# A change to a kernel

A Trainium2 kernel in Tile. Each change is traced through the code before it is run; then its result is given, and at the end why.

## The inputs

From the reference program:

~~~python
D_MODEL = 1024
BATCH = 1
SEQ = 512
DEPTH = 2
D_MIX = D_MODEL
MLA_HEADS = 8
QK_NOPE_DIM = 64
QK_ROPE_DIM = 32
V_HEAD_DIM = 64
Q_LORA_RANK = 256
KV_LORA_RANK = 128
MLA_WIDTH = MLA_HEADS * V_HEAD_DIM
ROPE_THETA = 10000.0
Q_BLOCK = 128
SSM_WIDTH = D_MIX - MLA_WIDTH
SSM_GROUP = 16
SSM_GROUPS = SSM_WIDTH // SSM_GROUP
SSM_STATE = 64
DT_MIN = 0.001
DT_MAX = 0.1
IN_WIDTH = Q_LORA_RANK + KV_LORA_RANK + QK_ROPE_DIM + SSM_WIDTH
MEM_LEN = 256
X_HEADS = 4
X_HEAD_DIM = D_MODEL // X_HEADS
D_FF = -(-8 * D_MODEL // (3 * 256)) * 256
EPS = 1e-6
kernel_name = 'hybrid_mla_s5_memory_decoder'
~~~

The reference program's inputs, by name, type and shape:

~~~text
x: float32 [1, 512, 1024]
mem: float32 [1, 256, 1024]
positions: int32 [1, 512]
norm_mix_g: float32 [2, 1024]
w_in: float32 [2, 1024, 928]
q_norm_g: float32 [2, 256]
w_uq: float32 [2, 256, 768]
kv_norm_g: float32 [2, 128]
w_ukv: float32 [2, 128, 1024]
ssm_lambda_re: float32 [2, 32, 64]
ssm_lambda_im: float32 [2, 32, 64]
ssm_log_dt: float32 [2, 32]
ssm_b_re: float32 [2, 32, 64, 16]
ssm_b_im: float32 [2, 32, 64, 16]
ssm_c_re: float32 [2, 32, 16, 64]
ssm_c_im: float32 [2, 32, 16, 64]
ssm_d: float32 [2, 512]
ssm_w_glu: float32 [2, 512, 512]
ssm_b_glu: float32 [2, 512]
attn_out_g: float32 [2, 512]
ssm_out_g: float32 [2, 512]
w_out: float32 [2, 1024, 1024]
norm_x_g: float32 [2, 1024]
mem_norm_g: float32 [2, 1024]
w_xq: float32 [2, 1024, 1024]
w_xkv: float32 [2, 1024, 2048]
w_xo: float32 [2, 1024, 1024]
norm_ffn_g: float32 [2, 1024]
w_gate: float32 [2, 1024, 2816]
w_up: float32 [2, 1024, 2816]
w_down: float32 [2, 2816, 1024]
final_norm_g: float32 [1024]
~~~

## The kernel

This version passes the check below. Parts that the changes do not touch are left out, as marked.

~~~python
import math
from contextlib import ExitStack
import numpy as np
import concourse.bass as bass
import concourse.tile as tile
from concourse import mybir
from concourse._compat import with_exitstack
F32 = mybir.dt.float32
F32R = mybir.dt.float32r
I32 = mybir.dt.int32
AF = mybir.ActivationFunctionType
ALU = mybir.AluOpType
PSUM = bass.MemoryType.PSUM
DRAM = bass.MemoryType.DRAM
DM, S, L, MEM = 1024, 512, 2, 256
H, NOPE, ROPE, VD = 8, 64, 32, 64
QR, KVR = 256, 128
G, GC, ST = 32, 16, 64
DFF = 2816
NFF = DFF // 128
XH, XD = 4, 256
EPS = 1e-6
THETA = 10000.0
T = 8
NJ = S // T
KT = DM // 128
COLS = {}
# ... lines 28 to 32 left out
NCOL = _c
CID, CMASK, CE, CE16, CROPE = 0, 128, 256, 384, 400
NCONST = 404
MAGIC = 12582912.0
TWO_PI = 2.0 * math.pi
PI_A = 6.28125
PI_B = float(np.float32(np.floor((TWO_PI - PI_A) * 2.0 ** 21) / 2.0 ** 21))
PI_C = TWO_PI - PI_A - PI_B
PI_LIM = 3.1415925
FF_CHUNKS = ((0, 8), (8, 7), (15, 7))
# ... lines 43 to 46 left out
def lay_out(v):
# ... lines 48 to 51 left out
    out["pos"] = np.tile(v["positions"].reshape(1, S), (128, 1))
# ... lines 53 to 87 left out
    out["w_cq"] = np.stack([blocks(wi[l][:, :QR]) for l in range(L)])
    uq = v["w_uq"].reshape(L, QR, H, NOPE + ROPE)
    heads = []
    for h in range(H):
        n, x = uq[:, :, h, :NOPE], uq[:, :, h, NOPE:]
        xs = np.concatenate([x[:, :, 16:], x[:, :, :16]], axis=2)
        heads.append(np.concatenate([n, x, xs] if h % 2 == 0 else [x, xs, n], axis=2))
    uq = np.concatenate(heads, axis=2)
    uqb = np.stack([blocks(uq[l]) for l in range(L)])
    out["w_uq"] = uqb.reshape(L, 4, 2, 128, 256).transpose(0, 1, 3, 2, 4).reshape(L, 4, 128, 512)
    ukv = v["w_ukv"].reshape(L, KVR, H, NOPE + VD)
    out["w_ukv"] = np.concatenate([ukv[..., :NOPE].reshape(L, KVR, H * NOPE),
# ... lines 100 to 104 left out
    out["w_xk"] = np.stack([blocks(v["w_xkv"][l][:, :DM]) for l in range(L)])
    xv = v["w_xkv"][:, :, DM:].reshape(L, 4, 2, 128, 2, 512)
    out["w_xv"] = xv.transpose(0, 4, 1, 3, 2, 5).reshape(L, 8, 128, 1024)
    out["w_xo"] = np.stack([blocks(v["w_xo"][l]) for l in range(L)])
    out["w_gate"] = np.stack([blocks(v["w_gate"][l]) for l in range(L)])
    out["w_up"] = np.stack([blocks(v["w_up"][l]) for l in range(L)])
    for i, (k0, nk) in enumerate(FF_CHUNKS):
        out[f"w_down{i}"] = np.stack([blocks(v["w_down"][l][k0 * 128:(k0 + nk) * 128]) for l in range(L)])
    return {k: np.ascontiguousarray(a) for k, a in out.items()}
class Trunk:
    def __init__(self, ctx, tc, A, out, depth=L, dbg=None):
        self.tc, self.nc, self.A, self.out, self.dbg = tc, tc.nc, A, out, dbg or {}
        self.sb = ctx.enter_context(tc.tile_pool(name="sb", bufs=1))
        self.ps = ctx.enter_context(tc.tile_pool(name="ps", bufs=1, space=PSUM))
        self.dr = ctx.enter_context(tc.tile_pool(name="dr", bufs=1, space=DRAM))
        self.depth = depth
        self.n = 0
    BUFS = {"raw": 2, "whi": 2, "wlo": 2, "hi": 20, "lo": 20, "tmp": 5, "tmps": 2, "R": 4, "s5b": 6, "s5w": 3, "P": 2,
            "mm": 4, "s": 2, "t": 2, "sm": 8, "stat": 4, "sc": 3}
    def t(self, shape, tag, dtype=F32, name=None):
        self.n += 1
        return self.sb.tile(list(shape), dtype, tag=tag, name=name or f"{tag}{self.n}", bufs=self.BUFS.get(tag, 1))
    def p(self, tag):
        self.n += 1
        return self.ps.tile([128, 512], F32, tag=tag, name=f"{tag}{self.n}", bufs=self.BUFS[tag])
    def dram(self, shape, name):
        return self.dr.tile(list(shape), F32, tag=name, name=name)
    def load_w(self, ap):
        nc, width = self.nc, ap.shape[-1]
        raw = self.t([128, 1024], "raw")
        hi = self.t([128, 1024], "whi", F32R)
        lo = self.t([128, 1024], "wlo", F32R)
        raw, hi, lo = raw[:, :width], hi[:, :width], lo[:, :width]
        nc.sync.dma_start(raw, ap)
        nc.scalar.activation(hi, raw, AF.Copy)
        nc.vector.tensor_tensor(lo, raw, hi.bitcast(F32), ALU.subtract)
        return hi, lo
    def mm3(self, ps, pairs):
        n = len(pairs)
        for i, ((wh, wl), (xh, xl)) in enumerate(pairs):
            self.nc.tensor.matmul(ps, wh, xh, start=i == 0, stop=False)
            self.nc.tensor.matmul(ps, wh, xl, start=False, stop=False)
            last = self.nc.tensor.matmul(ps, wl, xh, start=False, stop=i == n - 1)
        return last
    def after(self, ins, dep):
        if dep is not None:
            self.tc.add_manual_dep(ins.ins, dep.ins.name,
                                   mybir.DependencyInfo(mybir.DependencyClass.NoSync, mybir.DependencyReason.DATA),
                                   reason="order")
        return ins
    def slot(self):
        return self.t([128, 512], "hi", F32R), self.t([128, 512], "lo", F32R)
    def split(self, src, scale=None, out=None, lo_eng=None, dep=None):
        nc = self.nc
        eng = lo_eng or nc.vector
        hi, lo = out or self.slot()
        if scale is None:
            a = nc.scalar.activation(hi, src, AF.Copy)
            b = eng.tensor_tensor(lo, src, hi.bitcast(F32), ALU.subtract)
        else:
            a = nc.scalar.activation(hi, src, AF.Copy, scale=scale)
            b = eng.scalar_tensor_tensor(lo, src, scale, hi.bitcast(F32), ALU.mult, ALU.subtract)
        self.after(a, dep)
        self.after(b, dep)
        return hi, lo
    def load_w_slots(self, ap):
        raw = self.t([128, 1024], "raw")
        width = ap.shape[-1]
        self.nc.sync.dma_start(raw[:, :width], ap)
        return [self.split(raw[:, c:c + 512]) for c in range(0, width, 512)]
    def stats(self, tiles, dim, add_eng=None, tag="tmp"):
# ... lines 176 to 186 left out
        ps = self.p("t")
        for b in range(nb):
            nc.tensor.matmul(ps[:, b:b + 1], acc[:, b * 128:(b + 1) * 128], self.ones[:, 0:1], start=True, stop=True)
        ms = self.t([128, 4], "stat")[:, :nb]
# ... lines 191 to 198 left out
        R = self.t([128, 512], "R")[:, :n]
# ... lines 200 to 202 left out
        nc, A = self.nc, self.A
# ... lines 204 to 211 left out
        self.ident = c[:, CID:CID + 128]
# ... lines 213 to 218 left out
        self.identr = self.t([128, 128], "identr", F32R)
        nc.scalar.activation(self.identr, self.ident, AF.Copy)
        self.maskr = self.t([128, 128], "maskr", F32R)
        nc.scalar.activation(self.maskr, c[:, CMASK:CMASK + 128], AF.Copy)
    def rope_tables(self):
        nc, c = self.nc, self.c
        pos = self.t([128, 512], "tmps", I32)
        nc.sync.dma_start(pos, self.A["pos"])
        w = self.t([128, 4, 512], "s5b")
        posf, ang, k, r = (w[:, i] for i in range(4))
        nc.vector.tensor_copy(posf, pos)
        nc.vector.tensor_scalar(ang, posf, c[:, CROPE:CROPE + 1], None, ALU.mult)
        self.reduce(ang, k, r)
        nc.vector.scalar_tensor_tensor(ang, r, -1.0, r, ALU.mult, ALU.max)
        nc.vector.tensor_scalar(ang, ang, c[:, CROPE + 1:CROPE + 2], c[:, CROPE + 3:CROPE + 4], ALU.mult, ALU.add)
        nc.vector.scalar_tensor_tensor(ang, r, c[:, CROPE + 2:CROPE + 3], ang, ALU.mult, ALU.add)
        self.base = []
        for r0 in (64, 0):
            b = self.t([128, 512], f"base{r0}")
            nc.vector.memset(b[64 - r0:128 - r0], 1.0)
            nc.scalar.activation(b[r0:r0 + 64], ang[r0:r0 + 64], AF.Sin)
            self.base.append(b)
    def load_h(self, src, split=False):
        self.hs = []
        for b in range(2):
# ... lines 244 to 259 left out
    def mem_stats(self):
        nc = self.nc
        acc = self.t([128, 512], "tmps")[:, :MEM]
        for k in range(KT):
            if k % 2 == 0:
                mem = self.t([128, 2, MEM], "tmps")
                nc.sync.dma_start(mem, self.A["memT"][k:k + 2].rearrange("k p m -> p k m"))
            if k == 0:
                nc.scalar.activation(acc, mem[:, 0, :], AF.Square)
            else:
                sq = mem[:, k % 2, :]
                nc.scalar.activation(sq, sq, AF.Square)
                nc.gpsimd.tensor_tensor(acc, acc, sq, ALU.add)
        ps = self.p("t")
        for b in range(2):
            nc.tensor.matmul(ps[:, b:b + 1], acc[:, b * 128:(b + 1) * 128], self.ones[:, 0:1], start=True, stop=True)
        ms = self.t([128, 4], "stat")[:, :2]
        nc.vector.tensor_scalar(ms, ps[:, :2], 1.0 / DM, EPS, ALU.mult, ALU.add)
        self.mcol = self.t([128, 2], "mcol")
        nc.gpsimd.tensor_tensor(self.mcol, ms, self.mhalf[:, :2], ALU.pow)
        dg = self.t([128, 4, 128], "tmps")[:, :2]
        nc.vector.tensor_tensor(dg, self.ident.unsqueeze(1).to_broadcast([128, 2, 128]),
                                self.mcol.unsqueeze(2).to_broadcast([128, 2, 128]), ALU.mult)
        ps2 = self.p("t")[:, :MEM]
        nc.tensor.matmul(ps2, self.ones, dg.rearrange("p a b -> p (a b)"), start=True, stop=True)
        self.mR = self.t([128, MEM], "mR")
        nc.scalar.activation(self.mR, ps2, AF.Copy)
    def s5_params(self, l):
        nc, V, P = self.nc, self.nc.vector, self.nc.gpsimd
        slot = self.t([128, 2048], "s5b")
# ... lines 290 to 306 left out
        k, r, ab, sn, cs = sl(), sl(), sl(), sl(), sl()
# ... lines 308 to 313 left out
        Q = slot2[:, :960].rearrange("p (q w) -> p q w", q=4)
# ... lines 315 to 374 left out
        for q in range(4):
            qs = slice(4 * q, 4 * q + 4)
            for ri in range(2):
                E = V if ri == 0 else P
# ... lines 379 to 392 left out
        for q in range(4):
            qs = slice(4 * q, 4 * q + 4)
            cas = []
            for ri in range(2):
                E = V if ri == 0 else P
# ... lines 398 to 421 left out
        self.s5 = (dBT, dCA, dQ, sa)
    def bmul(self, E, out, pw, lo, m, x, qs):
        E.tensor_tensor(out, pw[:, lo:lo + m, qs].rearrange("p t q -> p q t").unsqueeze(3).to_broadcast([128, 4, m, 16]),
                        x[:, qs, :].unsqueeze(2).to_broadcast([128, 4, m, 16]), ALU.mult)
    def g(self, l, name, k):
        o, w = COLS[name]
        return self.gn[:, l, o + k:o + k + 1]
    def normed(self, l, name):
        hs = self.hs
        _, R = self.stats(hs, DM)
        return [self.split(hs[k], self.g(l, name, k)) for k in range(KT)], R
    def mm_block(self, ap, X, ps, m=128):
        hi, lo = self.load_w(ap)
        self.mm3(ps, [((hi[:, k * m:(k + 1) * m], lo[:, k * m:(k + 1) * m]), X[k]) for k in range(len(X))])
    def in_proj(self, l):
        nc, A = self.nc, self.A
        X, R = self.normed(l, "mix")
# ... lines 439 to 452 left out
    def in_proj2(self, l, X, R):
        nc, A = self.nc, self.A
        ps = self.p("mm")
        self.mm_block(A["w_ckv"][l, 0], X, ps)
        ckv = self.t([128, 512], "tmp")
        nc.vector.tensor_tensor(ckv, ps, R, ALU.mult)
        self.kvcol, self.kvR = self.stats([ckv], KVR)
        self.ckv = self.split(ckv, self.g(l, "kv", 0))
        ps = self.p("mm")[:64]
        self.mm_block(A["w_kr"][l, 0], X, ps, 64)
        kr = self.t([128, 512], "tmp")[:64]
        nc.vector.tensor_tensor(kr, ps, R[:64], ALU.mult)
        nc.vector.tensor_tensor(kr, kr, self.base[1][:64], ALU.mult)
        ps = self.p("t")
        nc.tensor.matmul(ps, self.c[:64, CE:CE + 128], kr, start=True, stop=True)
        self.krot = self.t([128, 512], "tmp")
        nc.scalar.activation(self.krot, ps, AF.Copy)
        cqs = []
        self.cq = []
        for m in range(2):
            ps = self.p("mm")
            self.mm_block(A["w_cq"][l, m], X, ps)
            cq = self.t([128, 512], "tmp")
            nc.vector.tensor_tensor(cq, ps, R, ALU.mult)
            cqs.append(cq)
            self.cq.append(self.split(cq, self.g(l, "q", m)))
        _, Rq = self.stats(cqs, QR, add_eng=nc.vector)
        self.Rq = []
        for par in range(2):
            r = self.t([128, 512], "R")
            nc.vector.scalar_tensor_tensor(r, Rq, (NOPE + ROPE) ** -0.5, self.base[par], ALU.mult, ALU.mult)
            self.Rq.append(r)
    def mla_prep(self, l):
        nc, A = self.nc, self.A
        krh, krl = self.split(self.krot)
        wk, wv = self.load_w_slots(A["w_ukv"][l])
        vs = []
        for tb in range(4):
            ps = self.p("mm")
            ts = slice(tb * 128, (tb + 1) * 128)
            self.mm3(ps, [((self.ckv[0][:, ts], self.ckv[1][:, ts]), wv)])
            vs.append(self.split(ps, self.kvcol[:, tb:tb + 1]))
        a_all = self.t([128, 4, 512], "s5b")
        a_out = [a_all[:, k] for k in range(4)]
        self.mla_state = (krh, krl, wk, vs, a_out)
        return a_out
    def mla_head(self, l, hd):
        nc, A = self.nc, self.A
        krh, krl, wk, vs, a_out = self.mla_state
        pair, par = hd // 2, hd % 2
        if par == 0:
            (self.wq,) = self.load_w_slots(A["w_uq"][l, pair])
            ps = self.p("mm")
            cs = slice(pair * 128, (pair + 1) * 128)
            self.mm3(ps, [((wk[0][:, cs], wk[1][:, cs]), self.ckv)])
            self.kf = self.t([128, 512], "tmp")
            nc.vector.tensor_tensor(self.kf, ps, self.kvR, ALU.mult)
        wq, kf = self.wq, self.kf
        if True:
            if True:
                dep = None
                nr = slice(64 * par, 64 * par + 64)
                rr = slice(64 - 64 * par, 128 - 64 * par)
                kh, kl = self.slot()
                self.split(kf[nr], out=(kh[nr], kl[nr]), lo_eng=nc.gpsimd, dep=dep)
                self.after(nc.gpsimd.tensor_copy(kh[rr], krh[rr].bitcast(F32)), dep)
                self.after(nc.gpsimd.tensor_copy(kl[rr], krl[rr].bitcast(F32)), dep)
                ps = self.p("mm")
                o = par * 256
                self.mm3(ps, [((wq[0][:, o + k * 128:o + (k + 1) * 128], wq[1][:, o + k * 128:o + (k + 1) * 128]),
                               self.cq[k]) for k in range(2)])
                qf = self.t([128, 512], "tmp")
                nc.vector.tensor_tensor(qf, ps, self.Rq[par], ALU.mult)
                qh, ql = self.split(qf, lo_eng=nc.gpsimd, dep=dep)
                def score(ps, i):
                    n = 128 * (i + 1)
                    qs = slice(i * 128, n)
                    nc.tensor.matmul(ps, qh[:, qs], kh[:, :n], start=True, stop=False)
                    nc.tensor.matmul(ps, qh[:, qs], kl[:, :n], start=False, stop=False)
                    nc.tensor.matmul(ps, ql[:, qs], kh[:, :n], start=False, stop=False)
                    nc.tensor.matmul(ps[:, qs], self.identr, self.maskr, start=False, stop=True)
                po = self.p("mm")
                m0, m1 = (hd * 64, hd * 64 + 64) if par == 0 else (pair * 128, pair * 128 + 128)
                pov = po[:m1 - m0]
                for I in range(2):
                    i0, i1 = 2 * I, 2 * I + 1
                    if I == 0:
                        ps = self.p("s")
                        sc = [ps[:, 0:128], ps[:, 128:384]]
                    else:
                        sc = [self.p("s")[:, :384], self.p("s")]
                    score(sc[0], i0)
                    score(sc[1], i1)
                    p = [self.softmax(x) for x in sc]
                    for b in range(I + 1):
                        pt = self.p("t")
                        blk = [(2 * b, 0), (2 * b, 1), (2 * b + 1, 0), (2 * b + 1, 1)]
                        if b == I:
                            blk.pop(2)
                        n = 128 * len(blk)
                        for x, (kb, ii) in enumerate(blk):
                            nc.tensor.transpose(pt[:, x * 128:(x + 1) * 128], p[ii][:, kb * 128:(kb + 1) * 128],
                                                self.ident)
                        T_ = self.slot()
                        self.split(pt[:, :n], out=(T_[0][:, :n], T_[1][:, :n]))
                        for kk in range(2):
                            kb = 2 * b + kk
                            o = pov[:, (2 * I + (kb == i1)) * 128:(2 * I + 2) * 128]
                            vh, vl = (v[:, m0:m1] for v in vs[kb])
                            ph, pl = (x[:, kk * 256:min(n, kk * 256 + 256)] for x in T_)
                            nc.tensor.matmul(o, vh, ph, start=kb == 0, stop=False)
                            nc.tensor.matmul(o, vh, pl, start=False, stop=False)
                            last = nc.tensor.matmul(o, vl, ph, start=False, stop=kb == i1)
                a = a_out[pair]
                if par == 0:
                    nc.scalar.activation(a[0:64], po[0:64], AF.Copy)
                else:
                    nc.vector.tensor_copy(a[64:128], po[64:128])
    def softmax(self, ps):
        nc = self.nc
        n = ps.shape[-1]
        st = self.t([128, 4], "sm")
        nc.vector.tensor_reduce(st[:, 0:1], ps, mybir.AxisListType.X, ALU.max, negate=True)
        p = self.t([128, 512], "P")[:, :n]
        nc.scalar.activation(p, ps, AF.Exp, bias=st[:, 0:1], accum_out=st[:, 1:2])
        nc.vector.reciprocal(st[:, 2:3], st[:, 1:2])
        nc.vector.tensor_scalar(p, p, st[:, 2:3], None, ALU.mult)
        return p
    def s5_v(self, l):
        nc = self.nc
        dBT = self.s5[0]
        X = self.t([128, 2, 16, 8, 8], "s5b")
        Xf = X.rearrange("p r q a b -> p r q (a b)")
        for hf in range(2):
            for ri in range(2):
                ps = self.p("s")
                for qq in range(2):
                    q = hf * 2 + qq
                    w = self.t([128, 512], "s5w")
                    nc.sync.dma_start(w, dBT[ri, q])
                    for i in range(4):
                        for g2 in range(2):
                            nc.tensor.matmul(ps[g2 * 64:g2 * 64 + 64, (qq * 4 + i) * 64:(qq * 4 + i + 1) * 64],
                                             w[:, i * 128 + g2 * 64:i * 128 + g2 * 64 + 64],
                                             self.U2[:, (q * 4 + i) * 2 + g2, :], start=True, stop=True)
                nc.scalar.activation(Xf[:, ri, hf * 8:hf * 8 + 8], ps.rearrange("p (q j) -> p q j", j=64), AF.Copy)
        self.X = X
    def s5_scan(self, l):
        nc, V, P = self.nc, self.nc.vector, self.nc.gpsimd
        sa, X = self.s5[3], self.X
        Are, Aim = sa[:, 0], sa[:, 1]
        nAim = self.t([128, 9, 16], "nAim")
        V.tensor_scalar(nAim, Aim, -1.0, None, ALU.mult)
        def step(dst, src, k, nj):
            t1 = self.t([128, 2, 16, 8], "sc")[:, :, :, :nj]
            t2 = self.t([128, 2, 16, 8], "sc")[:, :, :, :nj]
            def c(x):
                return x[:, k].unsqueeze(2).to_broadcast([128, 16, nj])
            for ri in range(2):
                V.tensor_tensor(t1[:, ri], src[:, ri], c(Are), ALU.mult)
            V.tensor_tensor(t2[:, 0], src[:, 1], c(nAim), ALU.mult)
            V.tensor_tensor(t2[:, 1], src[:, 0], c(Aim), ALU.mult)
            V.tensor_tensor(t1, t1, t2, ALU.add)
            V.tensor_tensor(dst, dst, t1, ALU.add)
        for i in range(1, 8):
            step(X[:, :, :, :, i], X[:, :, :, :, i - 1], 1, 8)
        Sj = self.t([128, 2, 16, 8], "Sj")
        V.memset(Sj[:, :, :, 0:1], 0.0)
        V.tensor_copy(Sj[:, :, :, 1:8], X[:, :, :, 0:7, 7])
        for J in range(1, 7):
            step(Sj[:, :, :, J + 1:J + 2], Sj[:, :, :, J:J + 1], 8, 1)
        W = self.t([128, 2, 16, 8, 8], "s5b")
        def ab(x, ps):
            return x[:, 0:8, ps].rearrange("p i q -> p q i").unsqueeze(2).to_broadcast([128, 8, 8, 8])
        def sb(x):
            return x.unsqueeze(3).to_broadcast([128, 8, 8, 8])
        for hf in range(2):
            hs = slice(hf * 8, hf * 8 + 8)
            for ri, (c2, E) in enumerate(((nAim, V), (Aim, P))):
                t2 = self.t([128, 8, 8, 8], "tmps")
                E.tensor_tensor(W[:, ri, hs], ab(Are, hs), sb(Sj[:, ri, hs]), ALU.mult)
                E.tensor_tensor(t2, ab(c2, hs), sb(Sj[:, 1 - ri, hs]), ALU.mult)
                E.tensor_tensor(W[:, ri, hs], W[:, ri, hs], t2, ALU.add)
                E.tensor_tensor(W[:, ri, hs, :, 1:8], W[:, ri, hs, :, 1:8], X[:, ri, hs, :, 0:7], ALU.add)
        self.W = W.rearrange("p r q a b -> p r q (a b)")
    def s5_m0(self, l):
# ... lines 639 to 641 left out
        self.m0 = []
        for hf in range(2):
# ... lines 644 to 646 left out
            self.m0.append(m0)
    def s5_y(self, l):
        nc = self.nc
        dBT, dCA, dQ, sa = self.s5
        y = self.t([128, 32, 64], "s5b")
        dy = [self.dram([128, 16, 64], f"dy{l}_{i}") for i in range(2)]
        yv = y.rearrange("p (q g) j -> p q g j", g=2)
        for half in range(2):
            pss = [self.p("s") for _ in range(2)]
            for qq in range(2):
                q = half * 2 + qq
                ca = []
                for ri in range(2):
                    w = self.t([128, 512], "s5w")
                    nc.sync.dma_start(w, dCA[ri, q])
                    ca.append(w)
                if True:
                    for i in range(4):
                        o = [ps[:, (qq * 4 + i) * 64:(qq * 4 + i + 1) * 64] for ps in pss]
                        for ri in range(2):
                            for g2 in range(2):
                                rr = slice(g2 * 64, g2 * 64 + 64)
                                nc.tensor.matmul(o[g2], ca[ri][rr, i * 128:(i + 1) * 128],
                                                 self.W[rr, ri, q * 4 + i, :], start=ri == 0, stop=False)
                        for g2 in range(2):
                            gi = i * 2 + g2
                            nc.tensor.matmul(o[g2], self.m0[half][:, qq * 8 + gi, :], self.U2[:, q * 8 + gi, :],
                                             start=False, stop=True)
            for g2 in range(2):
                nc.scalar.activation(yv[:, half * 8:half * 8 + 8, g2, :],
                                     pss[g2].rearrange("p (q j) -> p q j", j=64), AF.Copy)
            gs = slice(half * 16, half * 16 + 16)
            nc.sync.dma_start(dy[half], y[:, gs])
            if half == 0:
                yS = self.t([128, 4, 8, 64], "s5b")
            for g8 in range(8):
                nc.sync.dma_start(yS[g8 * 16:(g8 + 1) * 16, half * 2:half * 2 + 2],
                                  dy[half].rearrange("(s c) (t g) j -> g c t s j", c=16, g=8)[g8])
        self.yS = yS
    def s5_gelu(self, l):
        nc, yS = self.nc, self.yS
        Gs = []
        for k in range(4):
            gl = self.t([128, 512], "tmps")
            nc.scalar.activation(gl, yS[:, k].rearrange("p s j -> p (s j)"), AF.Gelu_apprx_tanh)
            Gs.append(self.split(gl))
        self.Gs = Gs
    def s5_glu(self, l):
        nc, yS, Gs = self.nc, self.yS, self.Gs
        so_all = self.t([128, 4, 512], "s5b")
        s_out = [so_all[:, k] for k in range(4)]
        for half in range(2):
            wh, wl = self.load_w(self.A["w_glu"][l, half])
            for mm in range(2):
                m = half * 2 + mm
                ps = self.p("mm")
                self.mm3(ps, [((wh[:, mm * 512 + k * 128:mm * 512 + (k + 1) * 128],
                                wl[:, mm * 512 + k * 128:mm * 512 + (k + 1) * 128]), Gs[k]) for k in range(4)])
                sg = self.t([128, 512], "tmps")
                nc.scalar.activation(sg, ps, AF.Sigmoid, bias=self.g(l, "bglu", m))
                so = s_out[m]
                nc.vector.tensor_tensor(so.rearrange("p (j s) -> p s j", s=8), yS[:, m],
                                        sg.rearrange("p (s j) -> p s j", s=8), ALU.mult)
        return s_out
    def memg(self, l):
        nc = self.nc
        X = []
        for k in range(0, KT, 2):
            mem = self.t([128, 2, MEM], "tmps")
            nc.sync.dma_start(mem, self.A["memT"][k:k + 2].rearrange("k p m -> p k m"))
            hi, lo = self.slot()
            for j in range(2):
                cs = slice(j * 256, (j + 1) * 256)
                self.split(mem[:, j], self.g(l, "mem", k + j), out=(hi[:, cs], lo[:, cs]))
                X.append((hi[:, cs], lo[:, cs]))
        return X
    def xk_part(self, l, X, ms):
        if ms[0] == 0:
            self.xk = self.t([128, KT, MEM], "xk")
        for m in ms:
            ps = self.p("mm")[:, :MEM]
            self.mm_block(self.A["w_xk"][l, m], X, ps)
            self.nc.vector.tensor_tensor(self.xk[:, m], ps, self.mR, ALU.mult)
    def xv_part(self, l, X, half):
        nc = self.nc
        pss = [self.p("mm") for _ in range(2)]
        for kk in range(4):
            wh, wl = self.load_w(self.A["w_xv"][l, half * 4 + kk])
            for j in range(2):
                k = kk * 2 + j
                cs = slice(j * 512, (j + 1) * 512)
                for tb in range(2):
                    ts = slice(tb * 128, (tb + 1) * 128)
                    xh, xl = X[k][0][:, ts], X[k][1][:, ts]
                    nc.tensor.matmul(pss[tb], xh, wh[:, cs], start=k == 0, stop=False)
                    nc.tensor.matmul(pss[tb], xh, wl[:, cs], start=False, stop=False)
                    nc.tensor.matmul(pss[tb], xl, wh[:, cs], start=False, stop=k == KT - 1)
        return [self.split(pss[tb], self.mcol[:, tb:tb + 1]) for tb in range(2)]
    def residual(self, ps, m, spill=None):
        self.nc.vector.tensor_tensor(self.hs[m], ps, self.hs[m], ALU.add)
        if spill is not None:
            self.nc.sync.dma_start(spill[m], self.hs[m])
    def mix_out(self, l, a_out, s_out):
        nc = self.nc
        X = []
        self.load_h(self.A["xT"] if l == 0 else self.dh)
        for tiles, name in ((s_out, "ssm"), (a_out, "attn")):
            _, R = self.stats(tiles, 512)
            for k in range(4):
                nc.vector.scalar_tensor_tensor(tiles[k], tiles[k], self.g(l, name, k), R, ALU.mult, ALU.mult)
                X.append(self.split(tiles[k]))
        for m in range(KT):
            ps = self.p("mm")
            hi, lo = self.load_w(self.A["w_out"][l, m])
            order = [(k, X[(k + 4) % 8]) for k in (4, 5, 6, 7, 0, 1, 2, 3)]
            self.mm3(ps, [((hi[:, k * 128:(k + 1) * 128], lo[:, k * 128:(k + 1) * 128]), x) for k, x in order])
            self.residual(ps, m)
    def cross(self, l):
        nc, A = self.nc, self.A
        X, R = self.normed(l, "x")
        qs_ = []
        for m in range(KT):
            ps = self.p("mm")
            self.mm_block(A["w_xq"][l, m], X, ps)
            qf = self.t([128, 512], "tmp")
            nc.vector.scalar_tensor_tensor(qf, ps, XD ** -0.5, R, ALU.mult, ALU.mult)
            qs_.append(self.split(qf))
        O = []
        mg = self.memg(l)
        for hd in range(XH):
            K = self.split(self.xk[:, 2 * hd:2 * hd + 2, :].rearrange("p k m -> p (k m)"), lo_eng=nc.gpsimd)
            pts = []
            for i2 in range(2):
                ps = self.p("s")
                for ii in range(2):
                    i = i2 * 2 + ii
                    o = ps[:, ii * 256:(ii + 1) * 256]
                    q0 = slice(i * 128, (i + 1) * 128)
                    for k in range(2):
                        qh, ql = qs_[hd * 2 + k]
                        kh, kl = K[0][:, k * 256:(k + 1) * 256], K[1][:, k * 256:(k + 1) * 256]
                        nc.tensor.matmul(o, qh[:, q0], kh, start=k == 0, stop=False)
                        nc.tensor.matmul(o, qh[:, q0], kl, start=False, stop=False)
                        nc.tensor.matmul(o, ql[:, q0], kh, start=False, stop=k == 1)
                st = self.t([128, 6], "sm")
                nc.vector.tensor_reduce(st[:, 0:2], ps.rearrange("p (a m) -> p a m", a=2), mybir.AxisListType.X,
                                        ALU.max, negate=True)
                p = self.t([128, 2, 256], "P")
                for ii in range(2):
                    nc.scalar.activation(p[:, ii], ps[:, ii * 256:(ii + 1) * 256], AF.Exp, bias=st[:, ii:ii + 1],
                                         accum_out=st[:, 2 + ii:3 + ii])
                nc.vector.reciprocal(st[:, 4:6], st[:, 2:4])
                for ii in range(2):
                    nc.vector.tensor_scalar(p[:, ii], p[:, ii], st[:, 4 + ii:5 + ii], None, ALU.mult)
                pt = self.p("t")
                for mb in range(2):
                    for ii in range(2):
                        nc.tensor.transpose(pt[:, (mb * 2 + ii) * 128:(mb * 2 + ii + 1) * 128],
                                            p[:, ii, mb * 128:(mb + 1) * 128], self.ident)
                pts.append(self.split(pt))
            if hd % 2 == 0:
                vsp = self.xv_part(l, mg, hd // 2)
            for dt in range(2):
                ps = self.p("mm")
                c0 = (hd % 2) * 256 + dt * 128
                for i2 in range(2):
                    ms = [slice(mb * 256, (mb + 1) * 256) for mb in range(2)]
                    self.mm3(ps[:, ms[i2]], [
                        ((vsp[mb][0][:, c0:c0 + 128], vsp[mb][1][:, c0:c0 + 128]),
                         (pts[i2][0][:, ms[mb]], pts[i2][1][:, ms[mb]])) for mb in range(2)])
                of = self.t([128, 512], "tmp")
                nc.vector.tensor_copy(of, ps)
                O.append(self.split(of))
        for m in range(KT):
            ps = self.p("mm")
            self.mm_block(A["w_xo"][l, m], O, ps)
            self.residual(ps, m)
    def ffn(self, l, hook):
        nc, A = self.nc, self.A
        if l + 1 < self.depth:
            self.dh = self.dram([KT, 128, S], f"dh{l}")
        X, R = self.normed(l, "ffn")
        for ci, (k0, nk) in enumerate(FF_CHUNKS):
            Ys = []
            for m in range(k0, k0 + nk):
                pg = self.p("mm")
                self.mm_block(A["w_gate"][l, m], X, pg)
                gf = self.t([128, 512], "tmp")
                nc.vector.tensor_tensor(gf, pg, R, ALU.mult)
                nc.scalar.activation(gf, gf, AF.Silu)
                pu = self.p("mm")
                self.mm_block(A["w_up"][l, m], X, pu)
                uf = self.t([128, 512], "tmp")
                nc.vector.tensor_tensor(uf, pu, R, ALU.mult)
                nc.gpsimd.tensor_tensor(uf, uf, gf, ALU.mult)
                Ys.append(self.split(uf))
            if ci == 0:
                hook()
            for m in range(KT):
                ps = self.p("mm")
                self.mm_block(A[f"w_down{ci}"][l, m], Ys, ps)
                self.residual(ps, m, self.dh if ci == len(FF_CHUNKS) - 1 and l + 1 < self.depth else None)
    def final(self):
        nc = self.nc
        hs = self.hs
        _, R = self.stats(hs, DM)
        for k in range(KT):
            nc.vector.scalar_tensor_tensor(hs[k], hs[k], self.fin[:, k:k + 1], R, ALU.mult, ALU.mult)
            nc.sync.dma_start(self.out[k], hs[k])
    def run(self):
        self.setup()
        for l in range(self.depth):
            X, R = self.in_proj(l)
            if l == 0:
                self.rope_tables()
            self.in_proj2(l, X, R)
            mg = self.memg(l)
            if l == 0:
                self.s5_params(0)
                self.mem_stats()
            self.s5_m0(l)
            self.s5_v(l)
            a_out = self.mla_prep(l)
            self.s5_scan(l)
            for hd in range(H):
                self.mla_head(l, hd)
                self.xk_part(l, mg, [hd])
                if hd == 1:
                    self.s5_y(l)
                if hd == 3:
                    self.s5_gelu(l)
                if hd == 5:
                    s_out = self.s5_glu(l)
            self.mix_out(l, a_out, s_out)
            self.cross(l)
            self.ffn(l, lambda: self.s5_params(l + 1) if l + 1 < self.depth else None)
        self.final()
@with_exitstack
def trunk(ctx: ExitStack, tc: tile.TileContext, A: dict, out: bass.AP, depth: int = L):
    Trunk(ctx, tc, A, out, depth).run()
def kernel(**inputs):
    import concourse.bacc as bacc
    from concourse.bass_utils import run_bass_kernel_spmd
    arrays = lay_out(inputs)
    nc = bacc.Bacc("TRN2", target_bir_lowering=False, num_devices=1)
    A = {n: nc.dram_tensor(n, a.shape, mybir.dt.from_np(a.dtype), kind="ExternalInput").ap() for n, a in arrays.items()}
    out = nc.dram_tensor("outT", (KT, 128, S), F32, kind="ExternalOutput").ap()
    with tile.TileContext(nc, schedule_with_timeline_sim=True) as tc:
        trunk(tc, A, out)
    r = run_bass_kernel_spmd(nc, [arrays], core_ids=[0])
    return np.ascontiguousarray(r.results[0]["outT"].reshape(DM, S).T).reshape(1, S, DM)
~~~

## The check

Each version is built for the chip and then run in the instruction-level simulator with its race detector on. The run must end, and the outputs must be finite and agree with the reference within bounds. A version can fail by a data race, a semaphore race, a deadlock, NaN or inf, wrong values, a read of memory that it has not written, or a refusal by the build. The simulator fills memory that was never written with NaN and refuses most reads of bytes that still belong to an earlier tile. Tile gives a tile its slot at its first write; tiles of one tag take their slots in the order in which the code first writes them, while other ready work may be reordered; a deadlock over slots is found when the kernel is built. The race detector takes semaphore waits and drains, with what follows from them, as order. Queue order serves between TensorE's matmuls and transposes, except in the row-tile case below; on another engine it does not order a compute instruction's write after an earlier compute instruction's read, whatever the distance. It also counts as data races, when nothing orders them, two engines on one PSUM bank and 32-partition quadrant, reads included; two matmuls from different row tiles of one tiling mode into one bank and quadrant; and two Pool instructions in which different Q7 cores both read or both write the same 16 partitions, the cores being counted from each operand's start partition. A wait on an engine's compute instruction covers its earlier compute instructions. Most reads of SBUF or PSUM bytes last written under another tensor's name are refused, padding included.

## Change 1, to the kernel above

~~~diff
--- before.py
+++ after.py
@@ -119,8 +119,8 @@
         self.dr = ctx.enter_context(tc.tile_pool(name="dr", bufs=1, space=DRAM))
         self.depth = depth
         self.n = 0
-    BUFS = {"raw": 2, "whi": 2, "wlo": 2, "hi": 20, "lo": 20, "tmp": 5, "tmps": 2, "R": 4, "s5b": 6, "s5w": 3, "P": 2,
-            "mm": 4, "s": 2, "t": 2, "sm": 8, "stat": 4, "sc": 3}
+    BUFS = {"raw": 2, "whi": 2, "wlo": 2, "hi": 21, "lo": 21, "tmp": 5, "tmps": 2, "R": 4, "s5b": 6, "s5w": 3, "P": 4,
+            "mm": 3, "s": 3, "t": 2, "sm": 8, "stat": 4, "sc": 3}
     def t(self, shape, tag, dtype=F32, name=None):
         self.n += 1
         return self.sb.tile(list(shape), dtype, tag=tag, name=name or f"{tag}{self.n}", bufs=self.BUFS.get(tag, 1))
@@ -496,88 +496,105 @@
         a_out = [a_all[:, k] for k in range(4)]
         self.mla_state = (krh, krl, wk, vs, a_out)
         return a_out
-    def mla_head(self, l, hd):
-        nc, A = self.nc, self.A
+    def mla_qk(self, l, hd):
+        nc = self.nc
         krh, krl, wk, vs, a_out = self.mla_state
         pair, par = hd // 2, hd % 2
         if par == 0:
-            (self.wq,) = self.load_w_slots(A["w_uq"][l, pair])
+            (self.wq,) = self.load_w_slots(self.A["w_uq"][l, pair])
             ps = self.p("mm")
             cs = slice(pair * 128, (pair + 1) * 128)
             self.mm3(ps, [((wk[0][:, cs], wk[1][:, cs]), self.ckv)])
             self.kf = self.t([128, 512], "tmp")
             nc.vector.tensor_tensor(self.kf, ps, self.kvR, ALU.mult)
         wq, kf = self.wq, self.kf
-        if True:
-            if True:
-                dep = None
-                nr = slice(64 * par, 64 * par + 64)
-                rr = slice(64 - 64 * par, 128 - 64 * par)
-                kh, kl = self.slot()
-                self.split(kf[nr], out=(kh[nr], kl[nr]), lo_eng=nc.gpsimd, dep=dep)
-                self.after(nc.gpsimd.tensor_copy(kh[rr], krh[rr].bitcast(F32)), dep)
-                self.after(nc.gpsimd.tensor_copy(kl[rr], krl[rr].bitcast(F32)), dep)
-                ps = self.p("mm")
-                o = par * 256
-                self.mm3(ps, [((wq[0][:, o + k * 128:o + (k + 1) * 128], wq[1][:, o + k * 128:o + (k + 1) * 128]),
-                               self.cq[k]) for k in range(2)])
-                qf = self.t([128, 512], "tmp")
-                nc.vector.tensor_tensor(qf, ps, self.Rq[par], ALU.mult)
-                qh, ql = self.split(qf, lo_eng=nc.gpsimd, dep=dep)
-                def score(ps, i):
-                    n = 128 * (i + 1)
-                    qs = slice(i * 128, n)
-                    nc.tensor.matmul(ps, qh[:, qs], kh[:, :n], start=True, stop=False)
-                    nc.tensor.matmul(ps, qh[:, qs], kl[:, :n], start=False, stop=False)
-                    nc.tensor.matmul(ps, ql[:, qs], kh[:, :n], start=False, stop=False)
-                    nc.tensor.matmul(ps[:, qs], self.identr, self.maskr, start=False, stop=True)
-                po = self.p("mm")
-                m0, m1 = (hd * 64, hd * 64 + 64) if par == 0 else (pair * 128, pair * 128 + 128)
-                pov = po[:m1 - m0]
-                for I in range(2):
-                    i0, i1 = 2 * I, 2 * I + 1
-                    if I == 0:
-                        ps = self.p("s")
-                        sc = [ps[:, 0:128], ps[:, 128:384]]
-                    else:
-                        sc = [self.p("s")[:, :384], self.p("s")]
-                    score(sc[0], i0)
-                    score(sc[1], i1)
-                    p = [self.softmax(x) for x in sc]
-                    for b in range(I + 1):
-                        pt = self.p("t")
-                        blk = [(2 * b, 0), (2 * b, 1), (2 * b + 1, 0), (2 * b + 1, 1)]
-                        if b == I:
-                            blk.pop(2)
-                        n = 128 * len(blk)
-                        for x, (kb, ii) in enumerate(blk):
-                            nc.tensor.transpose(pt[:, x * 128:(x + 1) * 128], p[ii][:, kb * 128:(kb + 1) * 128],
-                                                self.ident)
-                        T_ = self.slot()
-                        self.split(pt[:, :n], out=(T_[0][:, :n], T_[1][:, :n]))
-                        for kk in range(2):
-                            kb = 2 * b + kk
-                            o = pov[:, (2 * I + (kb == i1)) * 128:(2 * I + 2) * 128]
-                            vh, vl = (v[:, m0:m1] for v in vs[kb])
-                            ph, pl = (x[:, kk * 256:min(n, kk * 256 + 256)] for x in T_)
-                            nc.tensor.matmul(o, vh, ph, start=kb == 0, stop=False)
-                            nc.tensor.matmul(o, vh, pl, start=False, stop=False)
-                            last = nc.tensor.matmul(o, vl, ph, start=False, stop=kb == i1)
-                a = a_out[pair]
-                if par == 0:
-                    nc.scalar.activation(a[0:64], po[0:64], AF.Copy)
-                else:
-                    nc.vector.tensor_copy(a[64:128], po[64:128])
-    def softmax(self, ps):
-        nc = self.nc
-        n = ps.shape[-1]
-        st = self.t([128, 4], "sm")
+        nr = slice(64 * par, 64 * par + 64)
+        rr = slice(64 - 64 * par, 128 - 64 * par)
+        kh, kl = self.slot()
+        self.split(kf[nr], out=(kh[nr], kl[nr]), lo_eng=nc.gpsimd)
+        nc.gpsimd.tensor_copy(kh[rr], krh[rr].bitcast(F32))
+        nc.gpsimd.tensor_copy(kl[rr], krl[rr].bitcast(F32))
+        ps = self.p("mm")
+        o = par * 256
+        self.mm3(ps, [((wq[0][:, o + k * 128:o + (k + 1) * 128], wq[1][:, o + k * 128:o + (k + 1) * 128]),
+                       self.cq[k]) for k in range(2)])
+        qf = self.t([128, 512], "tmp")
+        nc.vector.tensor_tensor(qf, ps, self.Rq[par], ALU.mult)
+        return (kh, kl), self.split(qf, lo_eng=nc.gpsimd)
+    def mla_score(self, qk, I):
+        nc = self.nc
+        (kh, kl), (qh, ql) = qk
+        if I == 0:
+            ps, p = self.p("s"), self.t([128, 512], "P")
+            sc = [(ps[:, 0:128], p[:, 0:128]), (ps[:, 128:384], p[:, 128:384])]
+        else:
+            sc = [(self.p("s")[:, :384], self.t([128, 512], "P")[:, :384]), (self.p("s"), self.t([128, 512], "P"))]
+        st = self.t([128, 8], "sm")
+        for ii, (ps, p) in enumerate(sc):
+            i = 2 * I + ii
+            n = 128 * (i + 1)
+            qs = slice(i * 128, n)
+            nc.tensor.matmul(ps, qh[:, qs], kh[:, :n], start=True, stop=False)
+            nc.tensor.matmul(ps, qh[:, qs], kl[:, :n], start=False, stop=False)
+            nc.tensor.matmul(ps, ql[:, qs], kh[:, :n], start=False, stop=False)
+            nc.tensor.matmul(ps[:, qs], self.identr, self.maskr, start=False, stop=True)
+        for ii, (ps, p) in enumerate(sc):
+            self.softmax(ps, p, st[:, 4 * ii:4 * ii + 4])
+        return [p for _, p in sc]
+    def mla_out(self, hd, I, p, po):
+        nc = self.nc
+        vs, a_out = self.mla_state[3:]
+        pair, par = hd // 2, hd % 2
+        m0, m1 = (hd * 64, hd * 64 + 64) if par == 0 else (pair * 128, pair * 128 + 128)
+        pov = po[:m1 - m0]
+        for b in range(I + 1):
+            pt = self.p("t")
+            blk = [(2 * b, 0), (2 * b, 1), (2 * b + 1, 0), (2 * b + 1, 1)]
+            if b == I:
+                blk.pop(2)
+            n = 128 * len(blk)
+            for x, (kb, ii) in enumerate(blk):
+                nc.tensor.transpose(pt[:, x * 128:(x + 1) * 128], p[ii][:, kb * 128:(kb + 1) * 128], self.ident)
+            T_ = self.slot()
+            self.split(pt[:, :n], out=(T_[0][:, :n], T_[1][:, :n]))
+            for kk in range(2):
+                kb = 2 * b + kk
+                o = pov[:, (2 * I + (kb == 2 * I + 1)) * 128:(2 * I + 2) * 128]
+                vh, vl = (v[:, m0:m1] for v in vs[kb])
+                ph, pl = (x[:, kk * 256:min(n, kk * 256 + 256)] for x in T_)
+                nc.tensor.matmul(o, vh, ph, start=kb == 0, stop=False)
+                nc.tensor.matmul(o, vh, pl, start=False, stop=False)
+                nc.tensor.matmul(o, vl, ph, start=False, stop=kb == 2 * I + 1)
+        if I == 1:
+            a = a_out[pair]
+            if par == 0:
+                nc.scalar.activation(a[0:64], po[0:64], AF.Copy)
+            else:
+                nc.vector.tensor_copy(a[64:128], po[64:128])
+    def mla(self, l, hooks):
+        qk = {hd: self.mla_qk(l, hd) for hd in range(2)}
+        prev, po = None, None
+        for u in range(2 * H + 1):
+            cur = None
+            if u < 2 * H:
+                hd, I = u // 2, u % 2
+                cur = (hd, I, self.mla_score(qk[hd], I))
+            if prev is not None:
+                if prev[1] == 0:
+                    po = self.p("mm")
+                self.mla_out(*prev, po)
+            if u < 2 * H and I == 1:
+                if hd + 2 < H:
+                    qk[hd + 2] = self.mla_qk(l, hd + 2)
+                if hd in hooks:
+                    hooks[hd]()
+            prev = cur
+    def softmax(self, ps, p, st):
+        nc = self.nc
         nc.vector.tensor_reduce(st[:, 0:1], ps, mybir.AxisListType.X, ALU.max, negate=True)
-        p = self.t([128, 512], "P")[:, :n]
         nc.scalar.activation(p, ps, AF.Exp, bias=st[:, 0:1], accum_out=st[:, 1:2])
         nc.vector.reciprocal(st[:, 2:3], st[:, 1:2])
         nc.vector.tensor_scalar(p, p, st[:, 2:3], None, ALU.mult)
-        return p
     def s5_v(self, l):
         nc = self.nc
         dBT = self.s5[0]
@@ -720,15 +737,21 @@
                 self.split(mem[:, j], self.g(l, "mem", k + j), out=(hi[:, cs], lo[:, cs]))
                 X.append((hi[:, cs], lo[:, cs]))
         return X
-    def xk_part(self, l, X, ms):
-        if ms[0] == 0:
-            self.xk = self.t([128, KT, MEM], "xk")
-        for m in ms:
+    def xk_part(self, l, X):
+        nc = self.nc
+        kh, kl = self.t([128, 4, 512], "s5b", F32R), self.t([128, 4, 512], "s5b", F32R)
+        self.xk = (kh, kl)
+        for m in range(KT):
             ps = self.p("mm")[:, :MEM]
             self.mm_block(self.A["w_xk"][l, m], X, ps)
-            self.nc.vector.tensor_tensor(self.xk[:, m], ps, self.mR, ALU.mult)
+            kf = self.t([128, 512], "tmp")[:, :MEM]
+            nc.vector.tensor_tensor(kf, ps, self.mR, ALU.mult)
+            cs = slice((m % 2) * 256, (m % 2) * 256 + 256)
+            self.split(kf, out=(kh[:, m // 2, cs], kl[:, m // 2, cs]))
     def xv_part(self, l, X, half):
         nc = self.nc
+        if half == 0:
+            self.xv = self.t([128, 2, 1024], "s5b", F32R), self.t([128, 2, 1024], "s5b", F32R)
         pss = [self.p("mm") for _ in range(2)]
         for kk in range(4):
             wh, wl = self.load_w(self.A["w_xv"][l, half * 4 + kk])
@@ -741,7 +764,9 @@
                     nc.tensor.matmul(pss[tb], xh, wh[:, cs], start=k == 0, stop=False)
                     nc.tensor.matmul(pss[tb], xh, wl[:, cs], start=False, stop=False)
                     nc.tensor.matmul(pss[tb], xl, wh[:, cs], start=False, stop=k == KT - 1)
-        return [self.split(pss[tb], self.mcol[:, tb:tb + 1]) for tb in range(2)]
+        for tb in range(2):
+            cs = slice(half * 512, half * 512 + 512)
+            self.split(pss[tb], self.mcol[:, tb:tb + 1], out=(self.xv[0][:, tb, cs], self.xv[1][:, tb, cs]))
     def residual(self, ps, m, spill=None):
         self.nc.vector.tensor_tensor(self.hs[m], ps, self.hs[m], ALU.add)
         if spill is not None:
@@ -761,62 +786,71 @@
             order = [(k, X[(k + 4) % 8]) for k in (4, 5, 6, 7, 0, 1, 2, 3)]
             self.mm3(ps, [((hi[:, k * 128:(k + 1) * 128], lo[:, k * 128:(k + 1) * 128]), x) for k, x in order])
             self.residual(ps, m)
-    def cross(self, l):
+    def cross(self, l, mg):
         nc, A = self.nc, self.A
         X, R = self.normed(l, "x")
-        qs_ = []
-        for m in range(KT):
+        O = []
+        def q_tile(m):
             ps = self.p("mm")
             self.mm_block(A["w_xq"][l, m], X, ps)
             qf = self.t([128, 512], "tmp")
             nc.vector.scalar_tensor_tensor(qf, ps, XD ** -0.5, R, ALU.mult, ALU.mult)
-            qs_.append(self.split(qf))
-        O = []
-        mg = self.memg(l)
-        for hd in range(XH):
-            K = self.split(self.xk[:, 2 * hd:2 * hd + 2, :].rearrange("p k m -> p (k m)"), lo_eng=nc.gpsimd)
-            pts = []
-            for i2 in range(2):
-                ps = self.p("s")
+            return self.split(qf)
+        def score(hd, q, i2):
+            ps = self.p("s")
+            for ii in range(2):
+                i = i2 * 2 + ii
+                o = ps[:, ii * 256:(ii + 1) * 256]
+                q0 = slice(i * 128, (i + 1) * 128)
+                for k in range(2):
+                    qh, ql = q[k]
+                    kh, kl = (x[:, hd, k * 256:(k + 1) * 256] for x in self.xk)
+                    nc.tensor.matmul(o, qh[:, q0], kh, start=k == 0, stop=False)
+                    nc.tensor.matmul(o, qh[:, q0], kl, start=False, stop=False)
+                    nc.tensor.matmul(o, ql[:, q0], kh, start=False, stop=k == 1)
+            st = self.t([128, 8], "sm")
+            nc.vector.tensor_reduce(st[:, 0:2], ps.rearrange("p (a m) -> p a m", a=2), mybir.AxisListType.X,
+                                    ALU.max, negate=True)
+            p = self.t([128, 2, 256], "P")
+            for ii in range(2):
+                nc.scalar.activation(p[:, ii], ps[:, ii * 256:(ii + 1) * 256], AF.Exp, bias=st[:, ii:ii + 1],
+                                     accum_out=st[:, 2 + ii:3 + ii])
+            nc.vector.reciprocal(st[:, 4:6], st[:, 2:4])
+            for ii in range(2):
+                nc.vector.tensor_scalar(p[:, ii], p[:, ii], st[:, 4 + ii:5 + ii], None, ALU.mult)
+            return p
+        def out(hd, p, i2, pos):
+            pt = self.p("t")
+            for mb in range(2):
                 for ii in range(2):
-                    i = i2 * 2 + ii
-                    o = ps[:, ii * 256:(ii + 1) * 256]
-                    q0 = slice(i * 128, (i + 1) * 128)
-                    for k in range(2):
-                        qh, ql = qs_[hd * 2 + k]
-                        kh, kl = K[0][:, k * 256:(k + 1) * 256], K[1][:, k * 256:(k + 1) * 256]
-                        nc.tensor.matmul(o, qh[:, q0], kh, start=k == 0, stop=False)
-                        nc.tensor.matmul(o, qh[:, q0], kl, start=False, stop=False)
-                        nc.tensor.matmul(o, ql[:, q0], kh, start=False, stop=k == 1)
-                st = self.t([128, 6], "sm")
-                nc.vector.tensor_reduce(st[:, 0:2], ps.rearrange("p (a m) -> p a m", a=2), mybir.AxisListType.X,
-                                        ALU.max, negate=True)
-                p = self.t([128, 2, 256], "P")
-                for ii in range(2):
-                    nc.scalar.activation(p[:, ii], ps[:, ii * 256:(ii + 1) * 256], AF.Exp, bias=st[:, ii:ii + 1],
-                                         accum_out=st[:, 2 + ii:3 + ii])
-                nc.vector.reciprocal(st[:, 4:6], st[:, 2:4])
-                for ii in range(2):
-                    nc.vector.tensor_scalar(p[:, ii], p[:, ii], st[:, 4 + ii:5 + ii], None, ALU.mult)
-                pt = self.p("t")
-                for mb in range(2):
-                    for ii in range(2):
-                        nc.tensor.transpose(pt[:, (mb * 2 + ii) * 128:(mb * 2 + ii + 1) * 128],
-                                            p[:, ii, mb * 128:(mb + 1) * 128], self.ident)
-                pts.append(self.split(pt))
-            if hd % 2 == 0:
-                vsp = self.xv_part(l, mg, hd // 2)
+                    nc.tensor.transpose(pt[:, (mb * 2 + ii) * 128:(mb * 2 + ii + 1) * 128],
+                                        p[:, ii, mb * 128:(mb + 1) * 128], self.ident)
+            th, tl = self.split(pt)
+            ms = [slice(mb * 256, (mb + 1) * 256) for mb in range(2)]
             for dt in range(2):
-                ps = self.p("mm")
-                c0 = (hd % 2) * 256 + dt * 128
-                for i2 in range(2):
-                    ms = [slice(mb * 256, (mb + 1) * 256) for mb in range(2)]
-                    self.mm3(ps[:, ms[i2]], [
-                        ((vsp[mb][0][:, c0:c0 + 128], vsp[mb][1][:, c0:c0 + 128]),
-                         (pts[i2][0][:, ms[mb]], pts[i2][1][:, ms[mb]])) for mb in range(2)])
-                of = self.t([128, 512], "tmp")
-                nc.vector.tensor_copy(of, ps)
-                O.append(self.split(of))
+                c0 = hd * 256 + dt * 128
+                self.mm3(pos[dt][:, ms[i2]], [((self.xv[0][:, mb, c0:c0 + 128], self.xv[1][:, mb, c0:c0 + 128]),
+                                               (th[:, ms[mb]], tl[:, ms[mb]])) for mb in range(2)])
+                if i2 == 1:
+                    of = self.t([128, 512], "tmp")
+                    nc.vector.tensor_copy(of, pos[dt])
+                    O.append(self.split(of))
+        q = {0: [q_tile(0), q_tile(1)]}
+        prev, pos = None, None
+        for u in range(2 * XH + 1):
+            cur = None
+            hd, i2 = u // 2, u % 2
+            if u < 2 * XH:
+                cur = (hd, score(hd, q[hd], i2), i2)
+                if i2 == 0 and hd % 2 == 0:
+                    self.xv_part(l, mg, hd // 2)
+                if i2 == 0 and hd + 1 < XH:
+                    q[hd + 1] = [q_tile(2 * hd + 2), q_tile(2 * hd + 3)]
+            if prev is not None:
+                if prev[2] == 0:
+                    pos = [self.p("mm") for _ in range(2)]
+                out(*prev, pos)
+            prev = cur
         for m in range(KT):
             ps = self.p("mm")
             self.mm_block(A["w_xo"][l, m], O, ps)
@@ -860,7 +894,6 @@
             if l == 0:
                 self.rope_tables()
             self.in_proj2(l, X, R)
-            mg = self.memg(l)
             if l == 0:
                 self.s5_params(0)
                 self.mem_stats()
@@ -868,17 +901,12 @@
             self.s5_v(l)
             a_out = self.mla_prep(l)
             self.s5_scan(l)
-            for hd in range(H):
-                self.mla_head(l, hd)
-                self.xk_part(l, mg, [hd])
-                if hd == 1:
-                    self.s5_y(l)
-                if hd == 3:
-                    self.s5_gelu(l)
-                if hd == 5:
-                    s_out = self.s5_glu(l)
-            self.mix_out(l, a_out, s_out)
-            self.cross(l)
+            so = []
+            self.mla(l, {1: lambda: self.s5_y(l), 3: lambda: self.s5_gelu(l), 5: lambda: so.append(self.s5_glu(l))})
+            mg = self.memg(l)
+            self.xk_part(l, mg)
+            self.mix_out(l, a_out, so[0])
+            self.cross(l, mg)
             self.ffn(l, lambda: self.s5_params(l + 1) if l + 1 < self.depth else None)
         self.final()
 @with_exitstack
~~~

### Trace

1. Hunks in order.
- BUFS: "hi"/"lo" 20→21, "P" 2→4, PSUM "mm" 4→3, "s" 2→3.
- `mla_head` is split into `mla_qk`, `mla_score`, `mla_out` and a pipelined `mla`; `softmax` takes `p` and `st` from the caller. Tags "hi", "lo", "P", "sm", "s", "t", "mm", "tmp", "raw".
- `xk_part` does all eight blocks into two "s5b" F32R tiles; the tag "xk" goes away.
- `xv_part` writes into two "s5b" tiles `self.xv`.
- `cross` is pipelined, takes `mg`, and makes q tiles on demand; `pos` holds two "mm" tiles.
- `run`: one `memg` per layer, after `mla`; its result lives through `mix_out` and `cross`.

2. Space. PSUM: 3+3+2 = 8 banks, as before (4+2+2). SBUF per partition: hi +2 KiB, lo +2 KiB, P +4 KiB, "sm" 8 × 8 bytes at most; "xk" (8×256×4 = 8 KiB) is removed. The net change is about zero. The new "s5b" tiles are 4×512×4 and 2×1024×4 = 8192 bytes, equal to the existing size. Space does not grow.

3. "mm" with three slots in `mla`. `po` is held from `mla_out(hd, 0)` at u=2hd+1 to its copy in `mla_out(hd, 1)` at u=2hd+2. Between them come `mla_qk` and `s5_glu`, each with short-lived tiles read directly after their matmuls. One held plus one transient fits.

4. "mm" in `cross`. u=0: `xv_part` takes two `pss`, both released by the closing splits, then the q tiles follow. u=1: `pos` takes two. u=2: `q_tile(4)` and `q_tile(5)` use the third slot in turn, then `out(0, p, 1)` frees `pos`. u=4 has hd=2, i2=0, so `xv_part(l, mg, 1)` is called before `out(*prev, pos)`. At that point `pos` of head 1 was first written at u=3 and is last read in `out(1, p, 1)`. Do two more tiles fit? `pos` 2 + `pss` 2 = 4 > 3. `pss[0]` gets the third slot; `pss[1]` waits for a `pos` slot.

5. Can `out(1, p, 1)` run ahead of the stalled `xv_part` and free that slot? Its transposes use "t", which `xv_part` does not touch. Its `th, tl = self.split(pt)` takes new "hi"/"lo" tiles. Code order in u=4 is: score, `xv_part` (splits with `out=` into "s5b", no hi tile), `q_tile(6)`, `q_tile(7)`, then `out`. Tiles of one tag are first written in code order, so `th` comes after the hi tiles of `q_tile(6)` and `q_tile(7)`. Each of those needs `ps = self.p("mm")`, written in code order after `pss[1]`. The chain is: `pss[1]` needs `pos` released, which needs the `mm3` reading `th`, which follows the q hi tile, which needs the "mm" tile of `q_tile(6)`, which follows `pss[1]`. `pss[0]` cannot finish and free its slot either: its later k use `load_w` tiles ("whi" 2 slots), and the kk=0 tile is held by the unissued `pss[1]` matmuls, so kk=2 takes the slot left by kk=1 and kk=3 the one left by kk=2. That last part needs care.

6. Correction of step 5's last sentence. With kk=0's whi slot held, kk=1, 2, 3 can rotate through the other slot only if each is released, but each is also read by `pss[1]` matmuls (`for tb in range(2)`). So kk=1 holds the second slot and kk=2 never gets one. `pss[0]` stops at k=3 of 8 and keeps its bank. The cycle is closed: all three "mm" slots are held and none can be released.

7. An earlier place: "hi" (21 slots) in `mla`. Long-lived after `mla_prep`: `ckv` 1, `cq` 2, `krh` 1, `wk` 1, `vs` 4 = 9. `X` of `in_proj` ends in `in_proj2`; `mg` is no longer live. Initial `mla_qk` 0 and 1: `wq` 1 plus 2+2 gives 14. `T_` is transient, +1. At u=1 `mla_qk(2)`: head 0's k/q are dead after score(0,1), the new `wq`, k, q replace them. `Gs` adds 4 from u=7 to u=11: about 19 with `T_`. Fits within 21.

8. "P" with 4 slots: score I=0 takes 1, I=1 takes 2; current plus previous is 3. "s": I=0 one bank, I=1 two banks, each released by its softmax, with no dependence on later work. `s5_y` takes two more after those are released. In the I=0 bank both groups close with `stop=True` before the softmax reads; the second `start=True` clears bits only, as the Trainium skill page "PSUM — Partial Sum Buffer" states, so the data of the first stays readable. `po` column ranges: I=1 starts with `start=kb == 0` on columns 256:512 while 0:256 is finished. Sound.

9. "hi" in `mix_out`: `mg` 4 + `X` 8 = 12. In `cross`: `mg` 4, `X` 8, q0 2, q1 2 = 16 at u=0; u=1 `th` transient; u=2: q0 is dead after u=1, q2 adds 2, `th` 1, `O` 2: 4+8+2+2+2+1 = 19. u=4: q1 dead after u=3; 4+8+q2 2+O 2+q3 2 = 18, plus `th` and two O = 21, with `mg` freed if `xv_part` finished. No earlier block here.

10. "s5b" (6 slots). At `xk_part`: `a_all`, `so_all`, `kh`, `kl` = 4; `X`, `W`, `y`, `yS` have had their last printed reads. `load_h` is partly left out, and its tag is not printed. If `hs` uses two "s5b" tiles, `mix_out` holds 6, then `a_all` and `so_all` are freed, and `cross` holds `hs` 2, `xk` 2, `xv` 2 = 6. It fits either way on the printed lines.

11. Indices. `kh[:, m // 2, cs]` with m = 2hd+k matches the read `x[:, hd, k*256:(k+1)*256]`, and all eight blocks are written before `cross`. `xv[:, tb, half*512:...]` is read at `c0 = hd*256 + dt*128`: heads 0 and 1 read 0:512, written at u=0; heads 2 and 3 read 512:1024, written at u=4 and first read at u=5. The splits read PSUM on ScalarE and VectorE only; `lo_eng=nc.gpsimd` has SBUF sources `kf` and `qf`. In `pos[dt]`, the i2=0 group is finished before the i2=1 group starts. These close.

12. "tmp" (5 slots): `self.kf` is written in `mla_qk` of the even head and last read in the odd head's call, with one `qf` between; the hooks use "tmps" and "s5w". No pressure.

13. Weighing. Space, indices and the other tags hold. The one fault is the "mm" tag in `cross` at u=4 of layer 0: two `pos` tiles and two `pss` tiles against three slots, with the release of `pos` ordered behind the hi and mm tiles of `q_tile(6)`, and `pss[0]` tied to `pss[1]` through the two "whi" slots. It does not depend on the schedule, and a deadlock over slots is found at build. The forecast is a deadlock.

Verdict before the run: it deadlocks (chance of passing: 4 in 100).

### Result

The version deadlocked.

~~~text
DeadlockException: Deadlock detected!
Tile s5b973_4755 (needed by I-4756, InstDMACopy from kernel.py::291) is waiting for a slot of tag 's5b' of pool 'sb' (bufs=6); all of that tag's slots are held by s5b507_2302, s5b508_2303, s5b549_2584, s5b550_2586, s5b666_3101, s5b667_3102.
Tile whi750_3531 (needed by I-3534, InstActivation from kernel.py::139) is waiting for a slot of tag 'whi' of pool 'sb' (bufs=2); all of that tag's slots are held by whi744_3495, whi747_3513.
Tile raw756_3571 (needed by I-3574, InstDMACopy from kernel.py::138) is waiting for a slot of tag 'raw' of pool 'sb' (bufs=2); all of that tag's slots are held by raw749_3530, raw752_3548.
Tile mm742_3493 (needed by I-3503, InstMatmult from kernel.py::764) is waiting for a slot of tag 'mm' of pool 'ps' (bufs=3); all of that tag's slots are held by mm733_3448, mm734_3449, mm741_3492.
Tile t789_3742 (needed by I-3743, InstMatmult from kernel.py::826) is waiting for a slot of tag 't' of pool 'ps' (bufs=2); all of that tag's slots are held by t769_3644, t783_3700.
If the tiles on a line above must be live at the same time, raise bufs= for their tag or give some of them another tag.
  line 922, in kernel: with tile.TileContext(nc, schedule_with_timeline_sim=True) as tc:
~~~

## Trying a fix

Steps 4 to 6 found this fault. The waiting `mm742_3493` is `pss[1]` of `xv_part(l, mg, 1)`; `mm733` and `mm734` are head 1's `pos`, `mm741` is `pss[0]`. `whi750` waits behind `whi744` and `whi747`, which the unissued `pss[1]` matmuls read.

~~~diff
--- before.py
+++ after.py
@@ -843,6 +843,4 @@
             if u < 2 * XH:
                 cur = (hd, score(hd, q[hd], i2), i2)
-                if i2 == 0 and hd % 2 == 0:
-                    self.xv_part(l, mg, hd // 2)
                 if i2 == 0 and hd + 1 < XH:
                     q[hd + 1] = [q_tile(2 * hd + 2), q_tile(2 * hd + 3)]
@@ -851,4 +849,6 @@
                     pos = [self.p("mm") for _ in range(2)]
                 out(*prev, pos)
+            if u < 2 * XH and i2 == 0 and hd % 2 == 0:
+                self.xv_part(l, mg, hd // 2)
             prev = cur
         for m in range(KT):
~~~

At u=4 the q tiles pass in turn through the third "mm" slot, `out(1, p, 1)` frees both `pos` tiles, and only then does `xv_part` take two. Each half of `xv` is still written before its first reader, at u=1 and u=5. "hi" peaks at 21 of 21 even when `X` is counted as live. No buffer grows. What remains is a fault hidden behind this one, in the layer 1 "s5b" order or in a race, which seems less likely than a pass. Chance of passing: 83 in 100.

The patched version passed the check.

The pass confirms that ordering `xv_part` behind `out(*prev, pos)` cures the slot deadlock; it says nothing of a chip, where the patched version was not run. The patch gives up only `xv_part` as work placed between a score and the previous `out`; the q tiles stay there. "frees both `pos` tiles, and only then does `xv_part` take two" overstates the need: `pss[0]` can take the third slot, so one released `pos` tile suffices.

## Why change 1 failed

The rule comes from the message and the order of the code: the "mm" tiles that must live together have to fit `bufs`, and a tile's release must not queue behind the tile that waits for it.

Before the change "mm" had four slots, and `xv_part` ran before the head's output tile was taken, with no `pos` held over from an earlier trip.

On a chip. The build stops while the instructions are being ordered, so no program exists and nothing reaches a chip.

The trace in hindsight. Step 4 decided it (2 + 2 > 3), and steps 5 and 6 closed the cycle.

Step 5's "kk=2 takes the slot left by kk=1" was false; step 6 corrected it.

Step 9's 21 at u=4 counts `mg`. In the patched version `mg` is indeed live there, because `xv_part` now comes after `out`, and the count still fits 21 slots.

Step 10 rested on the left-out `load_h`; the patched version keeps "s5b" at 6 and passes, so it fits.

To carry over. When a change lowers a tag's bufs or software-pipelines a loop, count on each trip the tiles held over from the previous trip plus those that a call placed before their release needs together. If the sum exceeds bufs, follow the releasing instruction's new tiles in per-tag code order to see whether they queue behind the blocked tile.
